# A change to a kernel

A Trainium2 kernel in raw Bass. Each change is traced through the code before it is run; then its result is given, and at the end why.

## The inputs

From the reference program:

~~~python
D_MODEL = 1024
BATCH = 1
SEQ = 512
DEPTH = 1
D_POOL = D_MODEL // 2
POOL_WINDOWS = (2, 4, 8, 16)
N_POOL_GROUPS = len(POOL_WINDOWS)
POOL_GROUP_DIM = D_POOL // N_POOL_GROUPS
V_HEAD_DIM = 64
N_HEADS = (D_MODEL // 2) // V_HEAD_DIM
D_ATTN = N_HEADS * V_HEAD_DIM
D_MIX = D_POOL + D_ATTN
QK_NOPE_DIM = 64
QK_ROPE_DIM = 32
QK_DIM = QK_NOPE_DIM + QK_ROPE_DIM
Q_LORA_RANK = D_MODEL // 4
KV_LORA_RANK = D_MODEL // 8
ROPE_THETA = 10000.0
Q_BLOCK = 128
D_IN_PROJ = D_POOL + Q_LORA_RANK + KV_LORA_RANK + QK_ROPE_DIM
N_EXPERTS = 32
TOP_K = 4
D_EXPERT = D_MODEL
SWIGLU_ALPHA = 1.702
SWIGLU_LIMIT = 7.0
MOE_BLOCK = 128
RMS_EPS = 1e-6
H_A = 4
DK_A = 128
DV_A = 128
W_A = H_A * DV_A
CONV_W = 4
CHUNK = 64
H_B = 4
R_KV = 128
DV_B = 128
W_B = H_B * DV_B
H_IDX = 8
D_IDX = 64
TOPK_MAX = 256
N_BUCKETS = 32
MAX_EXACT = 16
MAX_DIST = 128
EPS = 1e-6
SPLITS = (3 * W_A, W_A, H_A, H_A, H_B * R_KV, R_KV, W_B, H_IDX * D_IDX, D_IDX, H_IDX)
D_IN = 3792
def setup_inputs(seed=0):
    out = dict(first_inputs(seed))
    for name, value in second_inputs(seed + 1).items():
        if name != "x":
            out[name + "_2"] = value
    return out
def setup_inputs(seed=0):
    import zlib
    import numpy as np
    out = dict(_drawn_inputs(seed))
    spreads = {}
    factors = {'b_gate_up': 8.0,
     'b_down': 8.0,
     'b_ada_2': 4.433,
     'g_gdn_2': 14.35,
     'g_kv_2': 8.0,
     'rel_bias_2': 2.917,
     'g_post_2': 3.882}
    for name, (base, spread) in spreads.items():
        noise = np.random.default_rng([zlib.crc32(name.encode()), seed]).standard_normal(out[name].shape)
        drawn = base * np.exp(spread * noise) if base else spread * noise
        out[name] = __import__('jax').numpy.asarray(drawn.astype(out[name].dtype))
    for name, factor in factors.items():
        out[name] = (out[name] * factor).astype(out[name].dtype)
    return out
~~~

## The kernel

This version passes the check below. Parts that the changes do not touch are left out, as marked.

~~~python
import math
from contextlib import ExitStack
import numpy as np
import concourse.bass as bass
from concourse import mybir
P = 128
F32, BF16, F16 = mybir.dt.float32, mybir.dt.bfloat16, mybir.dt.float16
F32R = mybir.dt.float32r
I32, U32 = mybir.dt.int32, mybir.dt.uint32
ALU = mybir.AluOpType
ACT = mybir.ActivationFunctionType
AX = mybir.AxisListType.X
S, D = 512, 1024
T, KT = S // P, D // P
EPS = 1e-6
# ... lines 16 to 20 left out
D_IN1 = D_POOL + QLAT + KVLAT + ROPE
# ... lines 22 to 29 stand in the diff
D_IN2 = 3792
# ... lines 31 to 34 left out
VEC = {}
# ... lines 36 to 63 left out
    half = ROPE // 2
# ... lines 65 to 85 left out
class Place:
    def __init__(self, base, at, end):
        self.base, self.at, self.end = base, at, end
    def align(self):
        self.at += -self.at % 8
        return self.at
    def take(self, *shape, dt=F32, parts=P):
        n = int(np.prod(shape))
        words = n if dt not in (BF16, F16) else (n + 1) // 2
        assert self.at + words <= self.end, (self.at, words, self.end)
        ap = self.base[0:parts, self.at:self.at + words]
        self.at += words
        if dt != F32:
            ap = ap.bitcast(dt)
        if len(shape) == 2:
            ap = ap.rearrange("p (a b) -> p a b", a=shape[0])
        if len(shape) == 3:
            ap = ap.rearrange("p (a b c) -> p a b c", a=shape[0], b=shape[1])
        return ap
RING = CHUNKS * 2048
REST = 28632
PARTS_AT = REST - 2 * (PARTS - EARLY) * 2048
def build(nc, a, out):
    with ExitStack() as ctx:
        sems, stages = {}, []
        def sig(name):
            if name not in sems:
                sems[name] = nc.alloc_semaphore(f"{name}_{len(stages)}")
            return sems[name]
        def retire(kept=""):
# ... lines 116 to 119 left out
        ring = ctx.enter_context(nc.sbuf_tensor("ring", [P, RING], F32))
        rest = ctx.enter_context(nc.sbuf_tensor("rest", [P, REST], F32))
# ... lines 122 to 128 left out
        hi = parts[0:EARLY] + parts[2 * EARLY:EARLY + PARTS]
        lo = parts[EARLY:2 * EARLY] + parts[EARLY + PARTS:]
# ... lines 131 to 136 stand in the diff
        m["mod_scale"] = keep.take(KT)
        m["mod_shift"] = keep.take(KT)
# ... lines 139 to 148 left out
        m["first_free"] = keep.at
        m["gateT"] = keep.take(T, P, parts=E)
# ... lines 151 to 157 stand in the diff
        first_block(nc, a, m)
        retire(("chunk_loaded", "rows_loaded"))
# ... lines 160 to 164 left out
def con(m, name, n, parts=P):
    return m["con"][0:parts, CON[name]:CON[name] + n]
def col(m, name, n=0, parts=P):
    at = VEC[name] + n
    return m["vecT"][0:parts, at:at + 1]
class Chain:
    def __init__(self, eng, sem):
        self.eng, self.sem, self.n = eng, sem, 0
    def link(self, ins):
        self.n += 1
        ins.then_inc(self.sem, 1)
        self.eng.wait_ge(self.sem, self.n)
def newton(nc, chain, y, v, tmp):
    chain.link(nc.vector.scalar_tensor_tensor(out=tmp, in0=v, scalar=-0.5, in1=y, op0=ALU.mult, op1=ALU.mult))
    chain.link(nc.vector.tensor_tensor(tmp, tmp, y, ALU.mult))
    return nc.vector.scalar_tensor_tensor(out=y, in0=tmp, scalar=1.5, in1=y, op0=ALU.add, op1=ALU.mult)
def first_block(nc, a, m):
    sig, bank, ring, rest, x = m["sig"], m["bank"], m["ring"], m["rest"], m["x"]
    keep = Place(rest, m["first_free"], REST)
    ident, ones = con(m, "ident", P), con(m, "ones", P)
# ... lines 185 to 187 left out
    xn = head.take(T, D)
    hT = head.take(KT, S)
# ... lines 190 to 226 left out
    ss, ssv, ssi, sst = (small[:, 4 * n:4 * n + 4] for n in range(4))
# ... lines 228 to 232 left out
    half = small[:, 156:157]
# ... lines 234 to 238 left out
    list_hot, xg = f["hot"], f["xg"]
    room = Place(rest, m["room"][0], m["room"][1])
    gateT, b_down = m["gateT"], m["b_down"]
    logits, picked, ranks, total = (room.take(T, E) for _ in range(4))
    hot, hot2 = (room.take(T * TOPK, E) for _ in range(2))
# ... lines 244 to 253 stand in the diff
    POOL_TURNS = [2 + 5 * g for g in range(GROUPS)]
# ... lines 255 to 261 left out
    with nc.Block() as block:
        @block.sync
        def _(sp):
# ... lines 265 to 267 left out
            rows = [("g_attn", a["g_attn_norm"].rearrange("l (r q) -> (l r) q", q=P)),
# ... lines 269 to 364 left out
                chain.link(nc.gpsimd.tensor_copy(pick[r, :], con(m, "ident", P)[r, 32 * q:32 * q + 32]))
# ... lines 366 to 680 left out
        def _(dve):
# ... lines 682 to 699 left out
                V.tensor_scalar(xn[:, t, :], x[:, t, :], ssi[:, t:t + 1], None, ALU.mult).then_inc(sig("xn_ready"), 1)
# ... lines 701 to 849 left out
            V.tensor_tensor(m["gates"], best[:, :, 0:TOPK], spread(best[:, :, 0], TOPK), ALU.subtract).then_inc(sig("best_ready"), 1)
            chain.link(V.tensor_copy(place_k.rearrange("p (t k) -> p t k", t=T), place_i[:, :, 0:TOPK]))
            chain.link(V.tensor_tensor(hot, repeat(con(m, "iota", E), T * TOPK), spread(place_k, E), ALU.is_equal))
# ... lines 853 to 859 left out
            chain.link(V.tensor_scalar(m["slot"][:, :, 0:E], logits, -1.0, None, ALU.add))
            for t in range(T):
                ins = V.tensor_scalar(list_hot[:, t, :], con(m, "iota", P), m["slot"][:, t, 0:1], None, ALU.is_equal)
# ... lines 863 to 867 left out
            chain.link(V.tensor_reduce(gsum, m["gates"], AX, ALU.add))
            chain.link(V.reciprocal(ginv, gsum))
            chain.link(V.tensor_tensor(m["gates"], m["gates"], spread(ginv, TOPK), ALU.mult))
            chain.link(V.tensor_tensor(hot2, hot, spread(m["gates"].rearrange("p t k -> p (t k)"), E), ALU.mult))
            V.tensor_reduce(total, hot2.rearrange("p (t k) e -> p t e k", t=T), AX, ALU.add).then_inc(sig("gate_by_expert"), 1)
            chain.link(V.tensor_scalar(extra, count, float(P), None, ALU.is_gt))
            chain.link(V.scalar_tensor_tensor(out=extra, in0=count, scalar=2.0 * P, in1=extra, op0=ALU.is_gt, op1=ALU.add))
# ... lines 875 to 883 stand in the diff
            chain.link(V.tensor_tensor(m["mod_shift"], bank[2][:, 0:8], m["vecT"][:, VEC["b_ada"]:VEC["b_ada"] + 8], ALU.add))
            chain.link(V.tensor_tensor(m["mod_scale"], bank[2][:, 8:16], m["vecT"][:, VEC["b_ada"] + 8:VEC["b_ada"] + 16], ALU.add))
            chain.link(V.scalar_tensor_tensor(out=m["mod_scale"], in0=m["mod_scale"], scalar=1.0, in1=m["vecT"][:, VEC["g_pre"]:VEC["g_pre"] + 8], op0=ALU.add, op1=ALU.mult))
# ... lines 887 to 896 left out
def repeat(ap, n):
    return ap.unsqueeze(1).broadcast_to([ap.shape[0], n] + list(ap.shape[1:]))
# ... lines 899 to 905 left out
def load_extra_chunk(sp, a, m, e, c):
    dst = m["ring"][0:P, c * 2048:(c + 1) * 2048]
    if c < 8:
        half, k = c // 4, 2 * (c % 4)
# ... lines 910 to 919 left out
def halve_to(nc, chain, out, ap):
    n = ap.shape[2]
    while n > 2:
        n //= 2
        chain.link(nc.gpsimd.tensor_tensor(ap[:, :, 0:n], ap[:, :, 0:n], ap[:, :, n:2 * n], ALU.add))
# ... lines 925 to 941 stand in the diff
    chain.link(P_.tensor_tensor(le, repeat(upto, MAX_EXTRA), spread(con(m, "iota16", MAX_EXTRA), E), ALU.subtract))
    chain.link(P_.tensor_scalar(le, le, 0.0, None, ALU.is_le))
# ... lines 944 to 947 left out
    chain.link(P_.tensor_tensor(le, le, repeat(r["extra"], MAX_EXTRA), ALU.mult))
    halve_to(nc, chain, bj, le)
    chain.link(P_.tensor_tensor(bj, con(m, "iota16", MAX_EXTRA), bj, ALU.subtract))
    chain.link(P_.tensor_scalar(m["extra"][:, 0:MAX_EXTRA], bj, 1.0, float(P), ALU.add, ALU.mult))
    return P_.tensor_copy(m["extra_i"][:, MAX_EXTRA:MAX_EXTRA + 1], upto[:, E - 1:E])
def expert_places(m, keep):
    f = {}
# ... lines 955 to 961 stand in the diff
# ... lines 962 to 969 left out
    keep.at = m["late_end"]
    m["b_gu"] = keep.take(2 * DE, dt=BF16)
    m["b_gu_end"] = keep.at
# ... lines 973 to 978 stand in the diff
    f = m["f"]
    ident, iota = con(m, "ident", P), con(m, "iota", P)
    b_gu, pick = m["b_gu"], m["pick"]
    hot, xg, xT_hi, xT_lo, sigm, up, act_, actT_hi, actT_lo, y = (
# ... lines 983 to 990 left out
    def wait_used(eng, i, c):
        eng.wait_ge(sig("chunk_used"), CHUNKS * i + c + 1)
    def flat(ap, h):
        return ap[:, 4 * h:4 * h + 4, :].rearrange("p k n -> p (k n)")
    with nc.Block() as block:
        @block.sync
        def _(sp):
            sp.dma_start(m["b_down"], a["b_down"][0]).then_inc(sig("b_down_loaded"), 16)
            sp.sem_inc(sig("y_stored"), 16)
            def store_rows(e):
                sp.wait_ge(sig("y_ready"), e + 3)
                sp.dma_start(m["y_dram"][bass.ts(e, P), :], y).then_inc(sig("y_stored"), 16)
# ... lines 1003 to 1021 left out
# ... lines 1022 to 1038 stand in the diff
                gather_rows(pool, m, f).then_inc(sig("rows_loaded"), 16)
            gather(1)
            store_routes(nc, m, chain)
            store_extra_blocks(nc, m, chain).then_inc(sig("routes_stored"), 1)
            with pool.Fori(1, E) as e:
                pool.wait_ge(sig("index_ready"), e + 2)
                pool.wait_ge(sig("rows_turned"), e + 1)
# ... lines 1046 to 1051 stand in the diff
            act.sem_inc(sig("hi_ready"), EARLY)
# ... lines 1053 to 1069 left out
            def copy_y(i):
                wait_used(act, i, CHUNKS - 1)
                act.wait_ge(sig("y_stored"), 16 * i)
                nc.scalar.activation(y[:, 0:512], bank[6][:], ACT.Copy)
                nc.scalar.activation(y[:, 512:D], bank[7][:], ACT.Copy).then_inc(sig("y_ready"), 1)
# ... lines 1075 to 1109 left out
            for c in (8, 9, 10):
# ... lines 1111 to 1121 stand in the diff
                for t in range(T):
                    ins = nc.tensor.matmul(bank[6][:, 0:1], hot[:, t, :], f["token"][:, t:t + 1], start=(t == 0), stop=(t == T - 1))
                ins.then_inc(sig("index_done"), 1)
            def turn_rows(n):
                pe.wait_ge(sig("rows_loaded"), 16 * n)
# ... lines 1127 to 1191 left out
                    down(i, c)
# ... lines 1193 to 1211 stand in the diff
            V = nc.vector
            dve.sem_inc(sig("lo_ready"), EARLY)
            dve.sem_inc(sig("hot_ready"), 1)
            dve.sem_inc(sig("index_ready"), 1)
            def make_lo(i, c, counts=1):
                dve.wait_ge(sig("hi_ready"), CHUNKS * i + c + 1)
                V.tensor_tensor(lo[c % PARTS], raw(c), hi[c % PARTS].bitcast(F32), ALU.subtract).then_inc(sig("lo_ready"), counts)
            def list_of(e):
                for t in range(T):
                    ins = V.tensor_scalar(hot[:, t, :], iota, m["slot"][:, t, bass.ds(e, 1)], None, ALU.is_equal)
# ... lines 1222 to 1280 left out
            for c in (6, 7):
# ... lines 1282 to 1287 stand in the diff
            for c in (8, 9, 10):
                make_lo(E, c)
# ... lines 1290 to 1298 stand in the diff
def extra_blocks(eng, m):
    return eng.value_load(m["extra_i"][0:1, MAX_EXTRA:MAX_EXTRA + 1], min_val=0, max_val=MAX_EXTRA)
def extra_experts(nc, a, m):
# ... lines 1302 to 1307 stand in the diff
        @block.sync
        def _(sp):
            n = extra_blocks(sp, m)
# ... lines 1311 to 1320 stand in the diff
                    for c in range(CHUNKS):
                        load_extra_chunk(sp, a, m, e, c)
                sp.wait_ge(sig("X_down_done"), n + 1)
# ... lines 1324 to 1327 left out
        def _(pool):
            n = extra_blocks(pool, m)
            with pool.If(n > 0):
                with pool.Fori(0, n) as j:
# ... lines 1332 to 1337 stand in the diff
            act.sem_inc(sig("X_y_ready"), 1)
            with act.If(n > 0):
                with act.Fori(0, n) as j:
                    for h in range(2):
                        act.wait_ge(sig(f"X_rows_turned{h}"), j + 1)
                        nc.scalar.activation(xT[:, 4 * h:4 * h + 4, :].rearrange("p k n -> p (k n)"), bank[4 + h][:], ACT.Copy).then_inc(sig(f"X_xT_ready{h}"), 1)
                    for h in range(2):
                        act.wait_ge(sig(f"X_gate_ready{h}"), j + 1)
                        nc.scalar.activation(sigm[:, h, :], gate[:, h, :], ACT.Sigmoid, scale=ALPHA).then_inc(sig(f"X_sigm_ready{h}"), 1)
# ... lines 1347 to 1368 stand in the diff
                    pe.wait_ge(sig("X_rows_loaded"), 16 * j + 16)
# ... lines 1370 to 1392 left out
                    for c in range(4):
# ... lines 1394 to 1397 left out
                        for k in range(2):
                            for q in range(2):
# ... lines 1400 to 1409 stand in the diff
                    for t in range(T):
                        ins = V.tensor_scalar(hot[:, t, :], iota, m["extra"][:, bass.ds(j, 1)], m["slot"][:, t, bass.ds(e, 1)], ALU.add, ALU.is_equal)
# ... lines 1412 to 1414 left out
                    for h in range(2):
                        dve.wait_ge(sig(f"X_gate_up_done{h}"), j + 1)
# ... lines 1417 to 1420 left out
                        V.tensor_tensor(up[:, h, :], up[:, h, :], gate[:, h, :], ALU.mult).then_inc(sig(f"X_gated{h}"), 1)
# ... lines 1422 to 1427 stand in the diff
    strict, negmask = con(m, "strict", P), con(m, "negmask", P)
# ... lines 1429 to 1432 left out
    state = LT[:, 0].rearrange("p h n -> p (h n)").rearrange("p (h n) -> p h n", h=HA)
# ... lines 1434 to 1441 stand in the diff
    back = Place(ring, 4 * 4096, RING)
# ... lines 1443 to 1446 left out
    diff, decay_row = step_L, cross
# ... lines 1448 to 1465 stand in the diff
    bias = keep.take(HB, S)
# ... lines 1467 to 1472 left out
    ss, ssv, ssi, sst, ss2 = (keep.take(T) for _ in range(5))
    best = keep.take(8)
    half = keep.take(1)
# ... lines 1476 to 1479 left out
    bias_sum, logits, probs = relu, taps[:, :, 0:S], square
# ... lines 1481 to 1486 left out
    def delta_chunk(i, step):
        t, at = divmod(i - 4, 3)
        return t if at == step and 0 <= t < T else None
# ... lines 1490 to 1497 stand in the diff
            sp.dma_start(g_kv, a["g_kv_2"].partition_broadcast(P)).then_inc(sig("g_kv_loaded"), 16)
            sp.dma_start(a_log, a["a_log_2"].partition_broadcast(P)).then_inc(sig("decay_loaded"), 16)
            sp.dma_start(dt_bias, a["dt_bias_2"].partition_broadcast(P)).then_inc(sig("decay_loaded"), 16)
            for n in range(2, len(GROUPS2)):
                if n >= 3:
# ... lines 1503 to 1509 stand in the diff
                    sp.dma_start(m["bias_dram"], bias_row).then_inc(sig("bias_stored"), 16)
                    sp.wait_ge(sig("bias_stored"), 16)
                    for h in range(HB):
                        src = bass.AP(m["bias_dram"].tensor, h * (S + P), [[1, P], [1, S]])
                        sp.dma_start(bias[:, h, :], src).then_inc(sig("bias_loaded"), 16)
# ... lines 1515 to 1530 left out
# ... lines 1531 to 1556 stand in the diff
# ... lines 1557 to 1589 left out
        def _(act):
            chain = Chain(act, sig("D_scalar_own"))
            A = nc.scalar
            def rsqrt(k, y, v):
                act.wait_ge(sig("var_ready"), k + 1)
# ... lines 1595 to 1615 stand in the diff
# ... lines 1616 to 1620 left out
            A.sem_inc(sig("small_ready"), 1)
# ... lines 1622 to 1626 left out
            for i in range(3 * HI):
# ... lines 1628 to 1632 left out
# ... lines 1633 to 1640 stand in the diff
            act.wait_ge(sig("decay_loaded"), 32)
            A.activation(a_log, a_log, ACT.Exp).then_inc(sig("a_exp"), 1)
            A.activation(s2, s2, ACT.Exp, scale=-1.0).then_inc(sig("ab_exp"), 1)
# ... lines 1644 to 1724 left out
            for h in range(HA):
                act.wait_ge(sig("o_logs"), h + 1)
                A.activation(flat(o_inv, h), flat(o_inv, h), ACT.Exp, scale=-0.5).then_inc(sig("rsqrt_ready"), 1)
            for t in range(T):
                for c in range(2):
                    act.wait_ge(sig("mix_done"), 2 * t + c + 1)
                    A.activation(square[:, c, :], bank[2 * (t % 2) + c][:], ACT.Square, accum_out=(ss, ss2)[c][:, t:t + 1]).then_inc(sig("mix_squared"), 1)
                    act.wait_ge(sig("mix_squared"), 2 * t + c + 1)
# ... lines 1733 to 1752 stand in the diff
# ... lines 1753 to 1949 left out
        def _(dve):
            chain = Chain(dve, sig("D_vector_own"))
            V = nc.vector
            def variance(v, s, scale):
                V.tensor_scalar(v, s, scale, EPS, ALU.mult, ALU.add).then_inc(sig("var_ready"), 1)
            def root(k, y, v, t):
# ... lines 1956 to 1980 stand in the diff
# ... lines 1981 to 2177 left out
    sig, bank = m["sig"], m["bank"]
# ... lines 2179 to 2184 left out
        turned = ident if n == 0 else inverseT[:, t, h, :]
        if n < 6:
            nc.tensor.matmul(bank[2 + i % 2][:, o], turned, cross[:, i % 2, h, :], start=True, stop=True, skip_group_check=True)
        ins = nc.tensor.matmul(bank[4 + i % 2][:, o], cross[:, i % 2, h, :], turned, start=True, stop=True, skip_group_check=True)
# ... lines 2189 to 2208 left out
~~~

## The check

Each version is built for the chip and then run in the instruction-level simulator with its race detector on. The run must end, and the outputs must be finite and agree with the reference within bounds. A version can fail by a data race, a semaphore race, a deadlock, NaN or inf, wrong values, a read of memory that it has not written, or a refusal by the build. The simulator fills memory that was never written with NaN and refuses most reads of bytes that still belong to an earlier tile.

## Change 1, to the kernel above

~~~diff
--- before.py
+++ after.py
@@ -22,8 +22,8 @@
 E, TOPK, DE = 32, 4, 1024
 ALPHA, LIMIT = 1.702, 7.0
 MAX_EXTRA = 16
-BLOCKS = E + MAX_EXTRA
 CHUNKS = 12
+SUM_BANKS = (1, 2, 3, 0, 4, 5, 6, 7)
 RAW, PARTS = 4, 6
 EARLY = 4
 HA, HB, HI, DI = 4, 4, 8, 64
@@ -131,6 +131,9 @@
         bank = [ctx.enter_context(nc.psum_tensor(f"bank{n}", [P, 512], F32)) for n in range(8)]
         keep = Place(rest, 0, REST)
         m = {"hi": hi, "lo": lo, "ring": ring, "rest": rest, "rounded": rounded, "bank": bank, "sig": sig}
+        m["results"] = [ring[:, at + n * D:at + (n + 1) * D] for at in (RAW * 2048, (RAW + EARLY) * 2048) for n in range(4)]
+        m["hT"] = ring[:, 12288:16384].rearrange("p (k n) -> p k n", k=KT)
+        m["xg"] = ring[:, 20480:24576].rearrange("p (t d) -> p t d", t=T)
         m["x"] = keep.take(T, D)
         m["con"] = keep.take(NCON)
         m["vecT"] = keep.take(P)
@@ -151,7 +154,7 @@
         m["b_down"] = keep.take(D, parts=E)
         m["free"] = keep.at
         m["h2_dram"] = nc.dram_tensor("h2_rows", [S, D], F32, kind="Internal").ap()
-        m["y_dram"] = nc.dram_tensor("expert_rows", [BLOCKS * P, D], F32, kind="Internal").ap()
+        m["y_dram"] = nc.dram_tensor("expert_rows", [(E - 1) * P, D], F32, kind="Internal").ap()
         m["bias_dram"] = nc.dram_tensor("bias_by_distance", [HB, S + P], F32, kind="Internal").ap()
         m["late_end"] = m["first_free"] + 9 * D
         m["f"] = expert_places(m, Place(rest, m["free"], PARTS_AT))
@@ -244,10 +247,10 @@
     best, place_k = room.take(T, 8), room.take(T * TOPK)
     place_i = room.take(T, 8, dt=U32)
     picked_b = room.take(T, E, dt=BF16)
-    count, extra, upto, base1, one_e = (room.take(E) for _ in range(5))
+    count, extra, upto, one_e = (room.take(E) for _ in range(4))
     gsum, ginv = room.take(T), room.take(T)
     ej, bj = room.take(MAX_EXTRA), room.take(MAX_EXTRA)
-    m["routes"] = {"hot": hot, "hot2": hot2, "ranks": ranks, "work": logits, "base1": base1, "upto": upto,
+    m["routes"] = {"hot": hot, "hot2": hot2, "ranks": ranks, "work": logits, "total": total, "upto": upto,
                    "extra": extra, "place_k": place_k, "ej": ej, "bj": bj}
     SCALE = QK ** -0.5
     N_ATT = T * H1
@@ -875,9 +878,6 @@
             chain.link(V.scalar_tensor_tensor(out=extra, in0=count, scalar=3.0 * P, in1=extra, op0=ALU.is_gt, op1=ALU.add))
             chain.link(V.memset(one_e, 1.0))
             chain.link(V.tensor_tensor_scan(upto, one_e, extra, 0.0, ALU.mult, ALU.add))
-            chain.link(V.tensor_tensor(base1, upto, extra, ALU.subtract))
-            chain.link(V.tensor_scalar(base1, base1, float(P), float(P * (E - 1)), ALU.mult, ALU.add))
-            chain.link(V.tensor_tensor(base1, base1, con(m, "base0", E), ALU.subtract))
             first_lo(2)
             first_lo(3)
             dve.wait_ge(sig("mod_summed"), 1)
@@ -925,17 +925,24 @@
     chain.link(nc.gpsimd.tensor_tensor(out, ap[:, :, 0], ap[:, :, 1], ALU.add))
 def store_routes(nc, m, chain):
     P_, r = nc.gpsimd, m["routes"]
-    work, ranks, hot, hot2, upto = r["work"], r["ranks"], r["hot"], r["hot2"], r["upto"]
-    chain.link(P_.tensor_scalar(work, ranks, float(P), None, ALU.is_ge))
-    chain.link(P_.tensor_tensor(work, work, repeat(r["base1"], T), ALU.mult))
-    chain.link(P_.tensor_tensor(work, work, ranks, ALU.add))
-    chain.link(P_.tensor_tensor(work, work, repeat(con(m, "base0", E), T), ALU.add))
+    work, ranks, hot, hot2, place_k = r["work"], r["ranks"], r["hot"], r["hot2"], r["place_k"]
+    gates = m["gates"].rearrange("p t k -> p (t k)")
+    chain.link(P_.tensor_copy(m["f"]["total"], r["total"]))
+    chain.link(P_.tensor_scalar(work, ranks, float(P - 1), None, ALU.is_le))
+    chain.link(P_.memset(work[:, :, E - 1], 0.0))
+    chain.link(P_.tensor_tensor(ranks, ranks, repeat(con(m, "base0", E), T), ALU.add))
+    chain.link(P_.tensor_scalar(ranks, ranks, 1.0, None, ALU.add))
+    chain.link(P_.tensor_tensor(work, work, ranks, ALU.mult))
     for k in range(TOPK):
         hk = hot.rearrange("p (t k) e -> p t k e", t=T)[:, :, k, :]
         h2k = hot2.rearrange("p (t k) e -> p t k e", t=T)[:, :, k, :]
         chain.link(P_.tensor_tensor(h2k, hk, work, ALU.mult))
-    halve_to(nc, chain, r["place_k"], hot2)
-    chain.link(P_.tensor_copy(m["dest"].rearrange("p t k -> p (t k)"), r["place_k"]))
+    halve_to(nc, chain, place_k, hot2)
+    kept = hot2[:, 0, 0:T * TOPK]
+    chain.link(P_.tensor_scalar(kept, place_k, 1.0, None, ALU.is_ge))
+    chain.link(P_.tensor_tensor(gates, gates, kept, ALU.mult))
+    chain.link(P_.tensor_scalar(place_k, place_k, 1.0, 0.0, ALU.subtract, ALU.max))
+    chain.link(P_.tensor_copy(m["dest"].rearrange("p t k -> p (t k)"), place_k))
 def store_extra_blocks(nc, m, chain):
     P_, r = nc.gpsimd, m["routes"]
     le, sums, upto, ej, bj = r["hot2"][:, 0:MAX_EXTRA, :], r["hot"][:, 0:MAX_EXTRA, :], r["upto"], r["ej"], r["bj"]
@@ -955,7 +962,7 @@
     def pair(name):
         at = keep.align()
         f[name] = keep.take(KT, P)
-        keep.take(KT, P)
+        f[name + "_second"] = keep.take(KT, P)
         for n, part in enumerate(("_hi", "_lo")):
             f[name + part] = m["rounded"](name + part, "rest", at + n * D, D).rearrange("p (k n) -> p k n", k=KT)
     pair("xT")
@@ -973,6 +980,13 @@
     pair("actT")
     f["y"] = keep.take(D)
     f["spare"] = keep.take(1)
+    f["total"] = keep.take(T, E)
+    m["square_x"], m["square_xg"], m["scale_at"], m["scale_xn"], m["scale_x"], m["var_x"] = (keep.take(T) for _ in range(6))
+    m["half"] = keep.take(1)
+    f["hot_gate"] = f["xg"][:, 0:T * P].rearrange("p (t n) -> p t n", t=T)
+    f["hot_gateT"] = f["xT"][:, 0:4, :]
+    f["g_final"] = f["xT_second"].rearrange("p k n -> p (k n)")
+    f["xn"] = m["rest"][:, m["room"][0]:m["room"][0] + 4 * D].rearrange("p (t d) -> p t d", t=T)
     return f
 def experts(nc, a, m):
     sig, bank, ring = m["sig"], m["bank"], m["ring"]
@@ -1022,17 +1036,20 @@
             for c in range(8, CHUNKS):
                 wait_lo(sp, E - 1, c)
                 load_chunk(sp, a, m, E - 1, c, c % RAW)
+            wait_used(sp, E - 1, 7)
+            sp.dma_start(f["g_final"], a["g_final"].rearrange("(o n) -> o n", o=1).partition_broadcast(P)).then_inc(sig("g_final_loaded"), 16)
             store_rows(E - 2)
+            for t in range(T):
+                sp.wait_ge(sig(f"results_loaded{t}"), 16 * TOPK)
             for n in range(2):
                 for c in (8 + 2 * n, 9 + 2 * n):
                     wait_lo(sp, E, c)
                 load_columns(sp, a, m, n).then_inc(sig(f"slot_loaded{n}"), 16)
-            store_rows(E - 1)
-            sp.wait_ge(sig("y_stored"), 16 * (E + 1))
-            sp.wait_ge(sig("b_down_loaded"), 16)
+            sp.wait_ge(sig("y_stored"), 16 * E)
         @block.gpsimd
         def _(pool):
             chain = Chain(pool, sig("B_pool_own"))
+            chain.link(nc.gpsimd.memset(m["half"], -0.5))
             def gather(e):
                 pool.wait_ge(sig("index_ready"), e + 1)
                 pool.wait_ge(sig("rows_turned"), e)
@@ -1046,6 +1063,15 @@
                 pool.sem_inc(sig("gather_begins"), 1)
                 gather_rows(pool, m, f).then_inc(sig("rows_loaded"), 16)
             pool.wait_ge(sig("rows_loaded"), 16 * (E + 1))
+            wait_used(pool, E - 1, 7)
+            pool.wait_ge(sig("y_stored"), 16 * E)
+            for n in range(T * TOPK):
+                t, k = n // TOPK, n % TOPK
+                if n >= 8:
+                    pool.wait_ge(sig("combined"), n - 7)
+                pool.indirect_dma_start(out=m["results"][n % 8], out_offset=None, in_=m["y_dram"],
+                                        in_offset=bass.IndirectOffsetOnAxis(ap=m["dest"][:, t, k:k + 1].bitcast(U32), axis=0)).then_inc(sig(f"results_loaded{t}"), 16)
+            finish_pool(nc, pool, m, chain, "")
         @block.scalar
         def _(act):
             act.sem_inc(sig("y_ready"), 2)
@@ -1111,11 +1137,17 @@
                 make_hi(E, c, E, (i, c))
             act.wait_ge(sig("act_turned0"), E)
             nc.scalar.activation(flat(actT_hi, 0), bank[4][:], ACT.Copy).then_inc(sig("actT_hi0"), 1)
+            copy_y(i)
             make_hi(E, 11, E, (i, 11))
             act.wait_ge(sig("act_turned1"), E)
             nc.scalar.activation(flat(actT_hi, 1), bank[5][:], ACT.Copy).then_inc(sig("actT_hi1"), 1)
-            copy_y(i)
+            act.wait_ge(sig("last_hot_turned"), 1)
+            nc.scalar.activation(f["hot_gateT"].rearrange("p t n -> p (t n)"), bank[0][:], ACT.Copy).then_inc(sig("last_hotT"), 1)
             copy_y(E)
+            for t in range(T):
+                act.wait_ge(sig("x_summed"), 2 * t + 2)
+                finish_act(nc, act, m, "", t)
+            finish_act(nc, act, m, "", T)
         @block.tensor
         def _(pe):
             def list_rows():
@@ -1193,19 +1225,48 @@
             i = E - 1
             for h in range(2):
                 pe.wait_ge(sig(f"act_ready{h}"), i)
-            pe.wait_ge(sig("y_ready"), i + 1)
             gate_ups(i, i, more=False)
             wait_actT(i)
+            pe.wait_ge(sig("y_ready"), i + 1)
             for c in (8, 9, 10):
                 down(i, c)
             turn_act(0, E)
             down(i, 11, counts=1 + 8)
             turn_act(1, E)
+            pe.wait_ge(sig("last_hot"), 1)
+            for t in range(T):
+                ins = nc.tensor.transpose(bank[0][:, t * P:(t + 1) * P], f["hot_gate"][:, t, :], ident)
+            ins.then_inc(sig("last_hot_turned"), 1)
             pe.wait_ge(sig("y_ready"), E + 1)
             for c in range(8, CHUNKS):
                 if c in (8, 10):
                     pe.wait_ge(sig(f"actT_lo{(c - 8) // 2}"), E)
                 down(E, c)
+            def expert_bias(n):
+                if n == 0:
+                    pe.wait_ge(sig("b_down_loaded"), 16)
+                if n == 3:
+                    pe.wait_ge(sig("last_hotT"), 1)
+                if n == 6:
+                    pe.wait_ge(sig("y_ready"), E + 2)
+                if n == 4:
+                    for h in range(2):
+                        pe.wait_ge(sig(f"actT_lo{h}"), E)
+                nc.tensor.matmul(bank[SUM_BANKS[n]][:], m["gateT"][:, n // 2, :], m["b_down"][:, (n % 2) * 512:(n % 2 + 1) * 512], start=True, stop=False, skip_group_check=True)
+            def last_rows(n):
+                pe.wait_ge(sig("last_hotT"), 1)
+                pe.wait_ge(sig("y_ready"), E + 2)
+                nc.tensor.matmul(bank[SUM_BANKS[n]][:], f["hot_gateT"][:, n // 2, :], y[:, (n % 2) * 512:(n % 2 + 1) * 512], start=False, stop=True, skip_group_check=True).then_inc(sig("last_summed"), 1)
+            expert_bias(0)
+            expert_bias(1)
+            for n in range(2 * T):
+                last_rows(n)
+                if n + 2 < 2 * T:
+                    expert_bias(n + 2)
+                if n == 5:
+                    finish_pe(nc, pe, m, "", 0)
+            for t in range(1, T):
+                finish_pe(nc, pe, m, "", t)
         @block.vector
         def _(dve):
             chain = Chain(dve, sig("B_vector_own"))
@@ -1282,6 +1343,12 @@
                 make_lo(i, c)
             act_lo(0, i)
             act_lo(1, i)
+            dve.wait_ge(sig("routes_stored"), 1)
+            dve.wait_ge(sig("rows_turned"), E)
+            dve.wait_ge(sig("rows_loaded"), 16 * (E + 1))
+            for t in range(T):
+                ins = V.tensor_scalar(f["hot_gate"][:, t, :], iota, m["slot"][:, t, E - 1:E], f["total"][:, t, E - 1:E], ALU.is_equal, ALU.mult)
+            ins.then_inc(sig("last_hot"), 1)
             for c in (8, 9, 10, 11):
                 make_lo(i, c, counts=1 if c < 11 else 1 + 8)
             activate(i)
@@ -1290,9 +1357,86 @@
             act_lo(0, E)
             make_lo(E, 11)
             act_lo(1, E)
+            x = m["x"]
+            dve.wait_ge(sig("routes_stored"), 1)
+            for t in range(T):
+                for k in range(TOPK):
+                    n = t * TOPK + k
+                    dve.wait_ge(sig(f"results_loaded{t}"), 16 * TOPK)
+                    if k:
+                        dve.wait_ge(sig("combined"), n)
+                    V.scalar_tensor_tensor(out=x[:, t, :], in0=m["results"][n % 8], scalar=m["gates"][:, t, k:k + 1], in1=x[:, t, :], op0=ALU.mult, op1=ALU.add).then_inc(sig("combined"), 1)
+                if t:
+                    finish_dve(nc, dve, m, chain, "", t - 1)
+                dve.wait_ge(sig("combined"), TOPK * (t + 1))
+                for c in range(2):
+                    n = 2 * t + c
+                    dve.wait_ge(sig("last_summed"), n + 1)
+                    o = x[:, t, c * 512:(c + 1) * 512]
+                    V.tensor_tensor(o, bank[SUM_BANKS[n]][:], o, ALU.add).then_inc(sig("x_summed"), 1)
+                dve.wait_ge(sig("x_summed"), 2 * t + 2)
+                if t == 0:
+                    dve.wait_ge(sig("g_final_loaded"), 16)
+                final_gain(nc, m, t).then_inc(sig("xg_ready"), 1)
+            finish_dve(nc, dve, m, chain, "", T - 1)
 def gather_rows(pool, m, f):
     return pool.indirect_dma_start(out=f["xg"], out_offset=None, in_=m["h2_dram"],
                                    in_offset=bass.IndirectOffsetOnAxis(ap=f["index"].bitcast(U32), axis=0))
+def final_gain(nc, m, t):
+    return nc.vector.tensor_tensor(m["xg"][:, t, :], m["x"][:, t, :], m["f"]["g_final"], ALU.mult)
+def finish_dve(nc, dve, m, chain, pre, t):
+    sig, V, c = m["sig"], nc.vector, slice(t, t + 1)
+    dve.wait_ge(sig(pre + "squares"), 2 * t + 2)
+    chain.link(V.scalar_tensor_tensor(out=m["scale_at"][:, c], in0=m["square_x"][:, c], scalar=EPS, in1=m["square_xg"][:, c], op0=ALU.mult, op1=ALU.add))
+    V.tensor_scalar(m["scale_at"][:, c], m["scale_at"][:, c], 1.0 / D, EPS * EPS, ALU.mult, ALU.add).then_inc(sig(pre + "scale_at"), 1)
+    if t == T - 1:
+        dve.wait_ge(sig(pre + "scale_xn"), T)
+        V.tensor_scalar(m["f"]["xn"][:, t, :], m["xg"][:, t, :], m["scale_xn"][:, c], None, ALU.mult).then_inc(sig(pre + "xn_last"), 1)
+        dve.wait_ge(sig(pre + "hT_turned"), 2 * T)
+        for k in range(4, KT):
+            o = slice((k - 4) * P, (k - 3) * P)
+            V.tensor_scalar(m["hT"][:, k, t * P:(t + 1) * P], m["bank"][SUM_BANKS[2 * t + 1]][:, o], m["mod_scale"][:, k:k + 1], m["mod_shift"][:, k:k + 1], ALU.mult, ALU.add)
+def finish_pool(nc, pool, m, chain, pre):
+    sig = m["sig"]
+    for t in range(T):
+        c = slice(t, t + 1)
+        pool.wait_ge(sig(pre + "scale_at"), t + 1)
+        nc.gpsimd.tensor_tensor(m["scale_xn"][:, c], m["scale_at"][:, c], m["half"], ALU.pow).then_inc(sig(pre + "scale_xn"), 1)
+    pool.wait_ge(sig(pre + "squares"), 2 * T)
+    chain.link(nc.gpsimd.tensor_scalar(m["var_x"], m["square_x"], 1.0 / D, EPS, ALU.mult, ALU.add))
+    chain.link(nc.gpsimd.tensor_tensor(m["scale_x"], m["var_x"], m["half"].broadcast_to([P, T]), ALU.pow))
+def finish_act(nc, act, m, pre, t):
+    sig, A, xn = m["sig"], nc.scalar, m["f"]["xn"]
+    def turned(t, halves):
+        for h in range(halves):
+            act.wait_ge(sig(pre + "hT_turned"), 2 * t + h + 1)
+            for k in range(4 * h, 4 * h + 4):
+                o = slice((k % 4) * P, (k % 4 + 1) * P)
+                A.activation(m["hT"][:, k, t * P:(t + 1) * P], m["bank"][SUM_BANKS[2 * t + h]][:, o], ACT.Identity, bias=m["mod_shift"][:, k:k + 1], scale=m["mod_scale"][:, k:k + 1])
+    if t < T:
+        c = slice(t, t + 1)
+        A.activation(xn[:, t, :], m["x"][:, t, :], ACT.Square, accum_out=m["square_x"][:, c]).then_inc(sig(pre + "squares"), 1)
+        act.wait_ge(sig(pre + "squares"), 2 * t + 1)
+        act.wait_ge(sig(pre + "xg_ready"), t + 1)
+        A.activation(xn[:, t, :], m["xg"][:, t, :], ACT.Square, accum_out=m["square_xg"][:, c]).then_inc(sig(pre + "squares"), 1)
+    if 1 <= t < T:
+        act.wait_ge(sig(pre + "scale_xn"), t)
+        act.wait_ge(sig(pre + "squares"), 2 * t)
+        A.activation(xn[:, t - 1, :], m["xg"][:, t - 1, :], ACT.Copy, scale=m["scale_xn"][:, t - 1:t]).then_inc(sig(pre + "xn_ready"), 1)
+    if 2 <= t <= T:
+        turned(t - 2, 2)
+    if t == T:
+        turned(T - 1, 1)
+def finish_pe(nc, pe, m, pre, t):
+    sig, xn = m["sig"], m["f"]["xn"]
+    if t < T - 1:
+        pe.wait_ge(sig(pre + "xn_ready"), t + 1)
+    else:
+        pe.wait_ge(sig(pre + "xn_last"), 1)
+    for h in range(2):
+        for k in range(4 * h, 4 * h + 4):
+            ins = nc.tensor.transpose(m["bank"][SUM_BANKS[2 * t + h]][:, (k % 4) * P:(k % 4 + 1) * P], xn[:, t, k * P:(k + 1) * P], con(m, "ident", P))
+        ins.then_inc(sig(pre + "hT_turned"), 1)
 def load_columns(sp, a, m, n):
     dst = m["ring"][:, (n % 3) * 4096:(n % 3 + 1) * 4096].rearrange("p (k n) -> p k n", k=KT)
     return sp.dma_start(dst, a["w_in_2"][0, :, GROUPS2[n]:GROUPS2[n] + 512].rearrange("(k p) n -> p k n", p=P))
@@ -1302,6 +1446,7 @@
     sig, bank, ring, f = m["sig"], m["bank"], m["ring"], m["f"]
     ident, iota = con(m, "ident", P), con(m, "iota", P)
     hot, xg, xT, gate, sigm, up, act_, actT, y = (f[n] for n in ("hot", "xg", "xT", "gate", "sigm", "up", "act", "actT", "y"))
+    hot_gate, hot_gateT, x = f["hot_gate"], f["hot_gateT"], m["x"]
     def expert(eng, j):
         return eng.value_load(m["extra_i"][0:1, bass.ds(j, 1)], min_val=0, max_val=E - 1)
     with nc.Block() as block:
@@ -1311,10 +1456,6 @@
             with sp.If(n > 0):
                 for q in range(2):
                     sp.wait_ge(sig(f"slot_loaded{q}"), 16)
-                for b in range(MAX_EXTRA):
-                    sp.dma_start(m["y_dram"][(E + b) * P:(E + b + 1) * P, :], y).then_inc(sig("X_filled"), 16)
-                sp.wait_ge(sig("X_filled"), 16 * MAX_EXTRA)
-                sp.sem_inc(sig("X_fill_done"), 1)
                 with sp.Fori(0, n) as j:
                     sp.wait_ge(sig("X_down_done"), j + 1)
                     e = expert(sp, j)
@@ -1332,6 +1473,7 @@
                     pool.wait_ge(sig("X_index_ready"), j + 1)
                     pool.sem_inc(sig("X_gather_begins"), 1)
                     gather_rows(pool, m, f).then_inc(sig("X_rows_loaded"), 16)
+                finish_pool(nc, pool, m, Chain(pool, sig("X_pool_own")), "X_")
         @block.scalar
         def _(act):
             n = extra_blocks(act, m)
@@ -1347,22 +1489,26 @@
                     for h in range(2):
                         act.wait_ge(sig(f"X_act_turned{h}"), j + 1)
                         nc.scalar.activation(actT[:, 4 * h:4 * h + 4, :].rearrange("p k n -> p (k n)"), bank[4 + h][:], ACT.Copy).then_inc(sig(f"X_actT_ready{h}"), 1)
-                    act.wait_ge(sig("X_fill_done"), 1)
                     act.wait_ge(sig("X_down_done"), j + 2)
+                    act.wait_ge(sig("X_rows_summed"), j + 1)
                     nc.scalar.activation(y[:, 0:512], bank[6][:], ACT.Copy)
                     nc.scalar.activation(y[:, 512:D], bank[7][:], ACT.Copy).then_inc(sig("X_y_ready"), 1)
-                    act.wait_ge(sig("X_y_ready"), j + 2)
-                    act.dma_start(m["y_dram"][bass.ds((j + E) * P, P), :], y).then_inc(sig("X_y_stored"), 16)
-                    act.wait_ge(sig("X_y_stored"), 16 * j + 16)
+                    act.wait_ge(sig("X_hot_turned"), j + 1)
+                    nc.scalar.activation(hot_gateT.rearrange("p t n -> p (t n)"), bank[4][:], ACT.Copy).then_inc(sig("X_hotT_ready"), 1)
+                act.wait_ge(sig("X_x_summed"), n + 1)
+                for t in range(T + 1):
+                    finish_act(nc, act, m, "X_", t)
         @block.tensor
         def _(pe):
             n = extra_blocks(pe, m)
             pe.sem_inc(sig("X_down_done"), 1)
+            pe.sem_inc(sig("X_rows_summed"), 1)
             with pe.If(n > 0):
                 with pe.Fori(0, n) as j:
                     e = expert(pe, j)
                     pe.wait_ge(sig("X_hot_ready"), j + 1)
                     pe.wait_ge(sig("X_y_ready"), j + 1)
+                    pe.wait_ge(sig("X_x_summed"), j + 1)
                     for t in range(T):
                         ins = nc.tensor.matmul(bank[6][:, 0:1], hot[:, t, :], f["token"][:, t:t + 1], start=(t == 0), stop=(t == T - 1))
                     ins.then_inc(sig("X_index_done"), 1)
@@ -1400,10 +1546,22 @@
                                 ins = nc.tensor.matmul(bank[6 + q][:], actT[:, 2 * c + k, :], w[:, k, q * 512:(q + 1) * 512],
                                                        start=(c == 0 and k == 0), stop=(c == 3 and k == 1), skip_group_check=True)
                     ins.then_inc(sig("X_down_done"), 1)
+                    pe.wait_ge(sig("X_hot_gate"), j + 1)
+                    for t in range(T):
+                        ins = nc.tensor.transpose(bank[4][:, t * P:(t + 1) * P], hot_gate[:, t, :], ident)
+                    ins.then_inc(sig("X_hot_turned"), 1)
+                    pe.wait_ge(sig("X_y_ready"), j + 2)
+                    pe.wait_ge(sig("X_hotT_ready"), j + 1)
+                    for q in range(2 * T):
+                        ins = nc.tensor.matmul(bank[q][:], hot_gateT[:, q // 2, :], y[:, (q % 2) * 512:(q % 2 + 1) * 512], start=True, stop=True)
+                    ins.then_inc(sig("X_rows_summed"), 1)
+                for t in range(T):
+                    finish_pe(nc, pe, m, "X_", t)
         @block.vector
         def _(dve):
             V = nc.vector
             n = extra_blocks(dve, m)
+            dve.sem_inc(sig("X_x_summed"), 1)
             with dve.If(n > 0):
                 with dve.Fori(0, n) as j:
                     e = expert(dve, j)
@@ -1422,6 +1580,24 @@
                         dve.wait_ge(sig(f"X_gated{h}"), j + 1)
                         dve.wait_ge(sig(f"X_sigm_ready{h}"), j + 1)
                         V.tensor_tensor(act_[:, h, :], up[:, h, :], sigm[:, h, :], ALU.mult).then_inc(sig(f"X_act_ready{h}"), 1)
+                    dve.wait_ge(sig("X_rows_turned1"), j + 1)
+                    for t in range(T):
+                        ins = V.tensor_scalar(hot_gate[:, t, :], hot[:, t, :], f["total"][:, t, bass.ds(e, 1)], None, ALU.mult)
+                    ins.then_inc(sig("X_hot_gate"), 1)
+                    dve.wait_ge(sig("X_rows_summed"), j + 2)
+                    for q in range(2 * T):
+                        o = x[:, q // 2, (q % 2) * 512:(q % 2 + 1) * 512]
+                        ins = V.tensor_tensor(o, bank[q][:], o, ALU.add)
+                    ins.then_inc(sig("X_x_summed"), 1)
+                chain = Chain(dve, sig("X_vector_own"))
+                dve.wait_ge(sig("X_x_summed"), n + 1)
+                for q in range(2):
+                    dve.wait_ge(sig(f"X_gate_up_done{q}"), n)
+                dve.wait_ge(sig("X_down_done"), n + 1)
+                for t in range(T):
+                    final_gain(nc, m, t).then_inc(sig("X_xg_ready"), 1)
+                for t in range(T):
+                    finish_dve(nc, dve, m, chain, "X_", t)
 def second_block(nc, a, m, out):
     sig, bank, ring, rest, x = m["sig"], m["bank"], m["ring"], m["rest"], m["x"]
     ident, ones, upper = con(m, "ident", P), con(m, "ones", P), con(m, "upper", P)
@@ -1434,8 +1610,7 @@
     v_new = LT[:, 1]
     o_square, o_var, o_inv, o_tmp = kg, qgT, u_sb, wT
     mid = Place(ring, 3 * 4096, 4 * 4096)
-    hT = mid.take(KT, S)
-    mid = Place(ring, 3 * 4096, 4 * 4096)
+    hT = m["hT"]
     inverse, inverseT = mid.take(T, HA, P), mid.take(T, HA, P)
     mid = Place(ring, 3 * 4096, 4 * 4096)
     mixT = mid.take(KT, S)
@@ -1448,18 +1623,16 @@
     back = Place(ring, 4 * 4096, RING)
     w_out = back.take(KT, D)
     keep = Place(rest, m["first_free"], REST)
-    rows = [ring[:, 3 * 4096 + n * D:3 * 4096 + (n + 1) * D] for n in range(12)] + [keep.take(D) for _ in range(4)]
+    keep.take(4 * D)
     w_small = keep.take(KT, 208)
     tables = Place(rest, keep.at - KT * 208, keep.at)
     levels, w_uv = tables.take(8, P), tables.take(HB, P)
     z_a, z_b = keep.take(HA, S), keep.take(HB, S)
-    xn = rest[:, keep.at - 4096:keep.at].rearrange("p (t d) -> p t d", t=T)
     over_rows = Place(rest, m["first_free"], m["first_free"] + 4 * D)
     q_bT, oT = over_rows.take(HB, S), over_rows.take(HA, S)
     ikT, ckvT, ckv = keep.take(S), keep.take(S), keep.take(T, P)
     score = [None] + [keep.take((t + 1) * P) for t in range(1, T)]
     relu = keep.take(2, S)
-    g_final = rest[:, keep.at - D:keep.at]
     taps = keep.take(2, S + 4)
     square = keep.take(2, S)
     var, inv, tmp = keep.take(S), keep.take(S), keep.take(S)
@@ -1490,8 +1663,6 @@
     with nc.Block() as block:
         @block.sync
         def _(sp):
-            sp.dma_start(g_final, a["g_final"].rearrange("(o n) -> o n", o=1).partition_broadcast(P)).then_inc(sig("g_final_loaded"), 16)
-            sp.wait_ge(sig("combined"), 3 * TOPK)
             sp.dma_start(w_small[:, :, 0:72], a["w_in_2"][0, :, 3720:3792].rearrange("(k p) n -> p k n", p=P)).then_inc(sig("w_small_loaded"), 16)
             sp.dma_start(w_small[:, :, 72:80], a["w_in_2"][0, :, 2048:2056].rearrange("(k p) n -> p k n", p=P)).then_inc(sig("w_small_loaded"), 16)
             sp.dma_start(w_small[:, :, 80:208], a["w_in_2"][0, :, 2568:2696].rearrange("(k p) n -> p k n", p=P)).then_inc(sig("w_small_loaded"), 16)
@@ -1503,7 +1674,6 @@
                     sp.wait_ge(sig("tile_done"), 4 * (n - 2) + (1 if n > 3 else 0))
                 load_columns(sp, a, m, n).then_inc(sig(f"slot_loaded{n % 3}"), 16)
                 if n == 2:
-                    sp.wait_ge(sig("combined"), 16)
                     sp.dma_start(bucket_rows, a["buckets"]).then_inc(sig("buckets_loaded"), 16)
                     sp.dma_start(rel_bias, a["rel_bias_2"]).then_inc(sig("buckets_loaded"), 16)
                     sp.wait_ge(sig("bias_row_ready"), 1)
@@ -1531,26 +1701,9 @@
         @block.gpsimd
         def _(pool):
             chain = Chain(pool, sig("D_pool_own"))
-            def gather_results(results):
-                for n in range(T * TOPK):
-                    t, k = n // TOPK, n % TOPK
-                    if n == 12:
-                        pool.wait_ge(sig("expert_bias_done"), 2 * T)
-                    pool.indirect_dma_start(out=rows[n], out_offset=None, in_=results,
-                                            in_offset=bass.IndirectOffsetOnAxis(ap=m["dest"][:, t, k:k + 1].bitcast(U32), axis=0)).then_inc(sig(f"rows_loaded{t}"), 16)
-            with pool.If(extra_blocks(pool, m) > 0):
-                gather_results(m["y_dram"])
-            with pool.Else():
-                gather_results(m["y_dram"][0:E * P, :])
             pool.wait_ge(sig("half_ready"), 1)
             def root_of(v, y):
                 return nc.gpsimd.tensor_tensor(y, v, half.broadcast_to([P, v.shape[1]]), ALU.pow)
-            for i in range(2):
-                for t in range(T):
-                    c = slice(t, t + 1)
-                    pool.wait_ge(sig(f"squares{i}"), t + 1)
-                    chain.link(nc.gpsimd.tensor_scalar(ssv[:, c], (ss, ss2)[i][:, c], 1.0 / D, EPS, ALU.mult, ALU.add))
-                    root_of(ssv[:, c], (ssi, sst)[i][:, c]).then_inc(sig(f"root{i}"), 1)
             pool.wait_ge(sig("var_ready"), 1)
             root_of(ssv, ssi).then_inc(sig("ckv_root"), 1)
             nc.gpsimd.memset(taps[:, 0, 0:3], 0.0)
@@ -1595,21 +1748,15 @@
                 chain.link(A.activation(y, v, ACT.Ln))
                 A.activation(y, y, ACT.Exp, scale=-0.5).then_inc(sig("rsqrt_ready"), 1)
             for t in range(T):
-                act.wait_ge(sig("combined"), TOPK * (t + 1))
-                chain.link(A.activation(xn[:, t, :], x[:, t, :], ACT.Square, accum_out=ss[:, t:t + 1]))
-                A.sem_inc(sig("squares0"), 1)
-            for t in range(T):
-                act.wait_ge(sig("x_normed"), t + 1)
-                chain.link(A.activation(xn[:, t, :], x[:, t, :], ACT.Square, accum_out=ss2[:, t:t + 1]))
-                A.sem_inc(sig("squares1"), 1)
-            for k in range(KT):
-                act.wait_ge(sig("hT_turned"), k + 1)
-                A.activation(hT[:, k, :], bank[k % 2][:], ACT.Identity, bias=m["mod_shift"][:, k:k + 1], scale=m["mod_scale"][:, k:k + 1]).then_inc(sig("hT_ready"), 1)
+                ins = A.activation(x[:, t, :], m["xg"][:, t, :], ACT.Copy, scale=m["scale_x"][:, t:t + 1])
+            ins.then_inc(sig("x_normed"), 1)
             act.wait_ge(sig("bias_row_done"), 1)
             A.activation(bias_row[:, 0:S], bank[7][0:HB, :], ACT.Copy)
             A.activation(bias_row[:, S:S + P], bank[6][0:HB, 0:P], ACT.Copy).then_inc(sig("bias_row_ready"), 1)
             for n in range(5):
                 act.wait_ge(sig("tile_done"), n + 1)
+                if n == 0:
+                    act.wait_ge(sig("x_normed"), 1)
                 if n < 4:
                     A.activation(iqT[:, n, :], bank[n % 2][:], ACT.Copy).then_inc(sig("tile_read"), 1)
                 else:
@@ -1633,8 +1780,6 @@
                 act.wait_ge(sig("index_done"), i + 1)
                 if i >= 2:
                     act.wait_ge(sig("relu_read"), i - 1)
-                if i == 0:
-                    act.wait_ge(sig("x_normed"), T)
                 A.activation(relu[:, i % 2, 0:n], bank[2 + i % 2][:, 0:n], ACT.Relu).then_inc(sig("relu_ready"), 1)
             act.wait_ge(sig("ab_ready"), 1)
             A.activation(beta, small[:, :, 8:12], ACT.Exp, scale=-1.0).then_inc(sig("b_exp"), 1)
@@ -1733,20 +1878,9 @@
         @block.tensor
         def _(pe):
             M = nc.tensor
-            for n in range(2 * T):
-                M.matmul(bank[n][:], m["gateT"][:, n // 2, :], m["b_down"][:, (n % 2) * 512:(n % 2 + 1) * 512], start=True, stop=True).then_inc(sig("expert_bias_done"), 1)
-            for k in range(KT):
-                if k >= 2:
-                    pe.wait_ge(sig("hT_ready"), k - 1)
-                for t in range(T):
-                    if k == 0:
-                        pe.wait_ge(sig("xn_ready"), t + 1)
-                    ins = M.transpose(bank[k % 2][:, t * P:(t + 1) * P], xn[:, t, k * P:(k + 1) * P], ident)
-                ins.then_inc(sig("hT_turned"), 1)
             pe.wait_ge(sig("buckets_loaded"), 32)
             M.matmul(bank[7][0:HB, :], rel_bias, bucket_rows[:, 0:S], start=True, stop=True)
             M.matmul(bank[6][0:HB, 0:P], rel_bias, bucket_rows[:, S:S + P], start=True, stop=True).then_inc(sig("bias_row_done"), 1)
-            pe.wait_ge(sig("hT_ready"), KT)
             def tile(i, w, c0, n):
                 if i >= 2:
                     pe.wait_ge(sig("tile_read"), i - 1)
@@ -1956,25 +2090,6 @@
                 dve.wait_ge(sig("rsqrt_ready"), k + 1)
                 chain.link(newton(nc, chain, y, v, t))
             V.memset(half, -0.5).then_inc(sig("half_ready"), 1)
-            for n in range(2 * T):
-                o = x[:, n // 2, (n % 2) * 512:(n % 2 + 1) * 512]
-                dve.wait_ge(sig("expert_bias_done"), n + 1)
-                V.tensor_tensor(o, bank[n][:], o, ALU.add).then_inc(sig("expert_bias_added"), 1)
-            for t in range(T):
-                dve.wait_ge(sig("expert_bias_added"), 2 * t + 2)
-                dve.wait_ge(sig(f"rows_loaded{t}"), 16 * TOPK)
-                for k in range(TOPK):
-                    n = t * TOPK + k
-                    if k:
-                        dve.wait_ge(sig("combined"), n)
-                    V.scalar_tensor_tensor(out=x[:, t, :], in0=rows[n], scalar=m["gates"][:, t, k:k + 1], in1=x[:, t, :], op0=ALU.mult, op1=ALU.add).then_inc(sig("combined"), 1)
-            dve.wait_ge(sig("g_final_loaded"), 16)
-            for t in range(T):
-                dve.wait_ge(sig("root0"), t + 1)
-                V.scalar_tensor_tensor(out=x[:, t, :], in0=x[:, t, :], scalar=ssi[:, t:t + 1], in1=g_final, op0=ALU.mult, op1=ALU.mult).then_inc(sig("x_normed"), 1)
-            for t in range(T):
-                dve.wait_ge(sig("root1"), t + 1)
-                V.tensor_scalar(xn[:, t, :], x[:, t, :], sst[:, t:t + 1], None, ALU.mult).then_inc(sig("xn_ready"), 1)
             dve.wait_ge(sig("ckv_squares"), 1)
             variance(ssv, ss, 1.0 / P)
             dve.wait_ge(sig("small_ready"), 1)
~~~

### Trace

1. Hunks in diff order.
 - Constants: BLOCKS is removed and SUM_BANKS added.
 - build: `results`, `hT` and `xg` views on the ring; `y_dram` shrinks to (E-1)*P = 3968 rows.
 - first_block: `base1` removed, `total` exported.
 - store_routes: new `dest` and `gates` arithmetic.
 - expert_places: `xT_second`, `total`, small columns, `half`, `hot_gate`, `hot_gateT`, `g_final`, `xn`.
 - experts: SP loads `g_final`; Pool gathers results; ACT moves `copy_y(i)` and gains finish_act; PE adds last-hot transposes, bias and row sums; DVE combines.
 - finish_* helpers are new.
 - extra_experts: rows go to x through matmuls, not DRAM.
 - second_block: combine, norm and transposes removed; x is scaled from `xg`.

2. Ring map. RING = 12*2048 = 24576. Raw slots are 0..8192, hi[0..3] 8192..16384, lo[0..3] 16384..24576. `results` 0-3 cover 8192..12288 (hi[0], hi[1]); 4-7 cover 16384..20480 (lo[0], lo[1]). `hT` is hi[2..3] and `xg` is lo[2..3]. Chunks map by c % 6, so chunks 6 and 7 are the last users of parts 0 and 1; the final pass E has only chunks 8..11, on parts 2..5. `wait_used(pool, E - 1, 7)` therefore frees `results`. `xg` is written after `last_summed`, which PE raises after down(E); TensorE matmuls complete in program order, as the Trainium skill's TensorE page states. That closes both.

3. Are all DRAM rows there? `y_stored` starts at 16 and gains 16 for each of experts 0..30: 512 = 16*E. Pool waits for exactly that, the full total, so no partial completion can pass it. The largest row written is 31*128-1 = 3967, inside the new tensor.

4. Routing. `ranks <= 127` gives 1, column 31 is zeroed, and the product is ranks+base0+1. The sum over e gives dest+1 for a kept choice, else 0. `kept` masks the gate; subtract 1 and max 0 gives a legal row. Does zeroing gates spoil `total`? It was reduced in the first block and is copied first. `kept` overwrites hot2 only after halve_to, through chain links. DVE reads gates after `routes_stored`. Choices of expert 31 come through hot_gate*total, and ranks of 128 and up through the extra block, so each choice counts once.

5. `hot_gate` overwrites f["xg"]. The last dummy gather could still be landing; `dve.wait_ge(sig("rows_loaded"), 16 * (E + 1))` covers it, and `rows_turned` E covers PE's reads. Could this wait hang? Pool already needed the same totals, and its last gather needs index_ready E+1. The lines producing the last list are left out; the `more=False` call suggests they precede.

6. `g_final` lies on xT_lo. SP waits for chunk 7 of pass E-1, the last gate/up use. `hot_gateT` lies on xT_hi, written after PE's transposes behind those matmuls. The extra block writes only f["xT"], the first 1024 words, so `g_final` survives.

7. Moved waits. copy_y(31) now precedes make_hi(E,11). It needs down(31,11), which needs turn_act(0,E) and lo(31,11); neither needs make_hi(E,11). y_stored 16*31 needs the store of expert 29, before SP's tail. PE's `y_ready` wait now follows gate_ups; whether that touches banks 6/7 is in left-out lines, while the visible users are down and index matmuls.

8. Sum banks. n=0,1,2 use banks 1,2,3, whose gate/up readers finished before act_ready E. n=3 is bank 0 after `last_hotT`. n=4,5 wait for actT_lo. n=6,7 wait for y_ready E+2. Each bank sees start=True then start=False with nothing in that bank between, so accumulation bits hold.

9. Result ring: gather 8 waits combined 1, gather 12 waits 5, gather 15 waits 8. Combine n-8 was the reader, so each slot is free. DVE waits the full 64 per t. All four SP waits on results_loaded resolve without `slot_loaded`.

10. Is there a cycle at PE's finish_pe(0) after n=5? It needs xn_ready 1: ACT t=1 needs x_summed 4 (last_summed 4, already issued), xg_ready 2, and scale_xn 1. Pool reaches finish_pool once combined is 8, met in DVE t=1 before finish_dve(0). DVE's squares 2 needs ACT t=0, needing only x_summed 2 and xg_ready 1. No cycle.

11. Last turn: t=3 uses banks 6 and 7. ACT reads 6 (`turned(T - 1, 1)`), DVE reads 7 after hT_turned 8. xn[:,3] is written by DVE after squares 8. For t<3, ACT rewrites xn[:,t-1] after squares 2t.

12. Algebra: xn = xg*(mean xg² + eps*mean x² + eps²)^-0.5, which equals normalising twice. x itself is untouched until the second block, so the extra block may still add to it.

13. Extra block, j=0: X_x_summed 1 and X_rows_summed 1 are preset. ACT writes y at rows_summed j+1; PE sums all eight banks after y_ready j+2 and hotT_ready j+1; DVE adds at j+2 and raises x_summed to j+2; the next PE trip waits j+1 of the new j. At the end ACT and DVE wait n+1. hot_gate waits X_rows_turned1; the next gather follows an index that PE computes after its transposes. Before writing `xg`, DVE waits X_down_done n+1, so the chunks there are consumed.

14. Second block: hT keeps address 12288. ACT reads `xg` into x; the iqT write waits `x_normed` 1. bucket_rows lost `combined` 16: does it lie on `xg`? Its place is left out. The old SP had already waited for 12, covering all ring rows, so the added 16 points at rows 12-15 in rest, not at `xg`. That is an inference.

15. `xn` takes 4096 words from room[0]; room's extent and the PARTS_AT total are in left-out lines. Growth is 153 words, with an assert in take. First use of xn comes after x_summed 2, when most expert scratch is dead; y and hot_gateT must lie outside, which is not visible.

16. Weighing: no printed line yields a fault. The riskiest new accesses are xn over room, unresolved here, and results over hi/lo parts, closed by `wait_used(pool, E - 1, 7)`. The forecast is a pass, with residual risk in hidden placements.

Verdict before the run: it passes the check (chance of passing: 77 in 100).

### Result

The version passed the check. It also gave the right result on a Trainium2 chip.

## Why change 1 passed

A near version failed with a data race:

~~~text
RaceCondition: Single-core race (core 0)
WRITE(rest) without proper synchronization with prior op WRITE(rest) that updates rows_loaded_0 to 528, but this WRITE only waited on rows_loaded_0 >= 512. The prior op is SDMA packets on SWDGE queue 0 (qPoolDynamic) engines 0,1,2,3,4,5,6,7,8,9,10,11,12,13,14,15 (#32 on engine 0).
Prior Instruction I-2227 :  PL DMACopy out=[dt.float32@rest_set+10539:[[28632, 128], [1, 1024]]] in=[dt.float32@h2_rows_set:[[1024, 512], [1, 1024]], dt.uint32@rest_set+10538:[[28632, 128], [1, 1]], R[Pool_last_index_2225]] queue=qPoolDynamic mode=Copy oob_is_err=True cce_op=AluOpType.bypass single_packet=False ant_dge_precooked=False  update:S[rows_loaded_0]+=16
[cut]
~~~

From that version to this one:

~~~diff
--- before.py
+++ after.py
@@ -155,5 +155,5 @@
         m["free"] = keep.at
         m["h2_dram"] = nc.dram_tensor("h2_rows", [S, D], F32, kind="Internal").ap()
-        m["y_dram"] = nc.dram_tensor("expert_rows", [E * P, D], F32, kind="Internal").ap()
+        m["y_dram"] = nc.dram_tensor("expert_rows", [(E - 1) * P, D], F32, kind="Internal").ap()
         m["bias_dram"] = nc.dram_tensor("bias_by_distance", [HB, S + P], F32, kind="Internal").ap()
         m["late_end"] = m["first_free"] + 9 * D
@@ -1346,4 +1346,5 @@
             dve.wait_ge(sig("routes_stored"), 1)
             dve.wait_ge(sig("rows_turned"), E)
+            dve.wait_ge(sig("rows_loaded"), 16 * (E + 1))
             for t in range(T):
                 ins = V.tensor_scalar(f["hot_gate"][:, t, :], iota, m["slot"][:, t, E - 1:E], f["total"][:, t, E - 1:E], ALU.is_equal, ALU.mult)
~~~

The easiest place to break is `hot_gate`, a view of `f["xg"][:, 0:T * P]`: its 512 words lie inside the 1024-word row buffer that every `gather_rows` call fills. One gather precedes `gather(1)`, and `pool.Fori(1, E)` adds 31, so there are 33, and the last raises `rows_loaded` to 16*33 = 528. That last gather is issued once `rows_turned` reaches E, the same value DVE waited on, so the wait cannot cover the gather's landing.

The passing version adds `dve.wait_ge(sig("rows_loaded"), 16 * (E + 1))` before `hot_gate` is written. The near version lacks it. The message names the Pool DMACopy from `h2_rows` that raises `rows_loaded_0` to 528, against a write that had waited only for 512. The second instruction is cut off; it is likely DVE's `V.tensor_scalar(f["hot_gate"]...`.

The deciding rule is the Trainium skill's DMA rule: data has landed only when the full increment has arrived. The other difference, `E * P` rows against `(E - 1) * P`, is harmless: the largest destination is 30*128+127 = 3967 of 3968 rows. The near version on a chip: not run.

The trace in hindsight. The forecast was right. Step 5 decided it: it named the last gather still landing and the wait for 16*33 = 528. One false step, step 11: "For t<3, ACT rewrites xn[:,t-1]"; the branch is `if 1 <= t < T`, so t = 1, 2 and 3, writing tiles 0 to 2. The conclusion there stands, since DVE writes tile 3. Step 5's list order leaned on `more=False`, step 7 on unseen bank use, step 14 on an inference about `bucket_rows`, and step 15 left the extent of `room` open. The pass in the simulator settles these doubts for the checker, and the chip run gave right results.

To carry over. When new data is placed over a gather's destination, count every gather that can come before that write, including the last unused one, and check that the new writer's waits cover that completion total, not only the reader that released the last gather.
